# Two-layer pooling and convolution mixer trunk with dense FFN and MoE

A Trainium2 kernel in raw Bass, and a series of changes to it. Each change is traced through the code, then its result is given.

Each of the two layers runs a mixer with a windowed-pool branch and a gated depthwise-convolution branch; layer 0 is followed by a dense FFN and layer 1 by expert passes over selected tokens. Weight blocks stream through six `raw` buffers. Scalar copies each block into `w_hi` and counts `hi_done`, Vector writes the remainder into `w_lo` and counts `lo_done`, and the Tensor engine adds three products per block in `mm3`. The products of the mixers and the dense FFN go to PSUM groups numbered by `GROUP`, six banks in rotation: `mm_done` counts finished groups and `evac` counts groups read out, so both counters stand for a named group only while the engines work in `GROUP` order. The convolution is shared, with tiles 0 and 2 on the Tensor engine through diagonal matrices built by GpSimd and tiles 1 and 3 on Vector.

## The inputs

The reference program's inputs, by name, type and shape:

~~~text
x_prompt: float32 [1, 256, 1024]
x_sample: float32 [8, 8, 1024]
state_pool: float32 [2, 8, 15, 512]
state_conv: float32 [2, 8, 30, 512]
meta_tokens: float32 [16, 1024]
norm1_g: float32 [2, 1024]
w_in: float32 [2, 1024, 1536]
pool_w: float32 [2, 4, 128, 128]
pool_scale: float32 [2, 512]
conv_dw_w: float32 [2, 31, 512]
conv_dw_b: float32 [2, 512]
conv_ln_g: float32 [2, 512]
conv_ln_b: float32 [2, 512]
conv_pw_w: float32 [2, 512, 512]
w_out: float32 [2, 1024, 1024]
norm2_g: float32 [2, 1024]
ffn_w_gate: float32 [1, 1024, 2816]
ffn_w_up: float32 [1, 1024, 2816]
ffn_w_down: float32 [1, 2816, 1024]
router_w: float32 [1, 1024, 8]
moe_w_gate: float32 [1, 8, 1024, 3584]
moe_w_up: float32 [1, 8, 1024, 3584]
moe_w_down: float32 [1, 8, 3584, 1024]
final_norm_g: float32 [1024]
~~~

## The kernel

This version passes the check below. Parts that the changes do not touch are left out, as marked.

~~~python
from contextlib import ExitStack
import concourse.bass as bass
from concourse import mybir
F32 = mybir.dt.float32
F32R = mybir.dt.float32r
I32 = mybir.dt.int32
U32 = mybir.dt.uint32
ALU = mybir.AluOpType
ACT = mybir.ActivationFunctionType
AX_X = mybir.AxisListType.X
ds = bass.ds
P = 128
MM_BANKS = 6
RAW = 6
SPLIT = 3
SLOT = 2048
RSQRT_SEED = float(0x5F3759DF)
def hybrid_trunk(nc, x_prompt, x_sample, state_pool, state_conv, meta_tokens, norm1_g, w_in, pool_w,
                 pool_scale, conv_dw_w, conv_dw_b, conv_ln_g, conv_ln_b, conv_pw_w, w_out, norm2_g,
                 ffn_w_gate, ffn_w_up, ffn_w_down, router_w, moe_w_gate, moe_w_up, moe_w_down,
                 final_norm_g, y_prompt, y_sample, pool_p, conv_p, pool_s, conv_s):
    D = x_prompt.shape[2]
    SEQ, META = x_prompt.shape[1], meta_tokens.shape[0]
    DB, DS = x_sample.shape[0], x_sample.shape[1]
    L = w_in.shape[0]
    PW = state_pool.shape[3]
    CW = state_conv.shape[3]
    PB, CB = state_pool.shape[2], state_conv.shape[2]
    TAPS = conv_dw_w.shape[1]
    FF = ffn_w_gate.shape[2]
    NE = router_w.shape[2]
    EF = moe_w_gate.shape[3]
    KD = D // P
    TP = META + SEQ
    T = TP + DB * DS
    TT = T // 3
    KC = CW // P
    NG = PW // P
    NFT = FF // P
    WINDOWS = [2 << g for g in range(NG)]
    assert (L, KD, KC, NG, T % 3) == (2, 8, 4, 4, 0) and TT <= P
    PSEG, CSEG = PB + TP, CB + TP
    PS1, CS1 = PB + DS, CB + DS
    PEXT, CEXT = PSEG + DB * PS1, CSEG + DB * CS1
    HB = DB // 2
    WIN_ORDER = [2, 4, 3, 5, 0, 1]
    PE_TILES, DVE_TILES = (0, 2), (1, 3)
    DIAG_TAPS = SLOT // P
    DIAG_PARTS = [(0, DIAG_TAPS), (DIAG_TAPS, TAPS)]
    S_DIAG, S_POOL_IN, S_POOL_W, S_PW, S_OUT = 4, 8, 10, 11, 12
    MIX_SLOTS = 16
    DOWN_PARTS = [[6, 6, 5, 5], [6, 6, 5, 5], [8, 8, 6], [8, 8, 6]]
    FFN_BASE = MIX_SLOTS
    N_GU = 2 * (FF // 256)
    DOWN_BASE = FFN_BASE + N_GU
    MIX_BASE = [0, DOWN_BASE + sum(len(x) for x in DOWN_PARTS)]
    MOE_BASE = MIX_BASE[1] + MIX_SLOTS
    NJ = EF // 512
    ES = 6 * NJ
    assert ES % RAW == 0
    NSEL = NE + 6
    def gate_slot(j):
        return 0 if j == 0 else 6 * j - 2
    def up_slot(j):
        return gate_slot(j) + 2
    def down_slot(j):
        return 6 * j + 8 if j < NJ - 1 else 6 * j + 4
    GROUP = {}
    def plan(*names):
        for name in names:
            GROUP[name] = len(GROUP)
    plan(*[("x", k) for k in range(KD)], ("params",))
    for l in range(L):
        plan(*[("win", l, 2 * s + i) for s in WIN_ORDER[:2] for i in (0, 1)])
        plan(("past_pool", l), ("past_conv", l, 0), ("past_conv", l, 1))
        plan(*[("win", l, 2 * s + i) for s in WIN_ORDER[2:4] for i in (0, 1)])
        plan(*[("conv", l, c) for c in PE_TILES])
        plan(*[("win", l, 2 * s + i) for s in WIN_ORDER[4:] for i in (0, 1)])
        plan(*[("pool", l, g) for g in range(NG)], *[("pw", l, m) for m in range(KC)])
        plan(*[("wout", l, m) for m in range(KD)])
        if l == 1:
            plan(*[("htok", t, i) for t in range(3) for i in (0, 1)])
        plan(*[("state", l, i) for i in range(5)])
        if l == 0:
            plan(*[("gu", u, i) for u in range(FF // 256) for i in range(4)])
            plan(*[("down", m) for m in range(KD)])
    N_GROUPS = len(GROUP)
    with ExitStack() as ctx:
        def sem(name):
            return ctx.enter_context(nc.semaphore(name))
        def sb(name, shape, dt=F32, at=ctx):
            return at.enter_context(nc.sbuf_tensor(name, shape, dt))
# ... lines 93 to 102 left out
        state_io = sb("state_io", [DB * PB, 5, 512])
        params = sb("params", [P, 64 + L * KC * TAPS])
        rw = sb("rw", [P, KD, NE])
        rwg = sb("rwg", [P, KD, NE])
        nt = sb("nt", [P, 3, 4])
        NG1, NG2, PSC, DWB, LNG, LNB = 0, 8, 16, 20, 24, 28
        def col(l, which, k):
            c = 32 * l + which + k
            return params[:, c:c + 1]
        def tap(l, c, j):
            at = 64 + (l * KC + c) * TAPS + j
            return params[:, at:at + 1]
# ... lines 115 to 172 left out
        POS = sb("POS", [TT, 3, NSEL], F32, moe)
        GT = sb("GT", [TT, 3, NSEL], F32, moe)
# ... lines 175 to 184 left out
        ps = ctx.enter_context(nc.psum_tensor("ps", [P, 8, 512], F32))
        SUM_BANK = ps[:, 6, 0:T]
        G_, U_, T_, X0, X1, X2 = (ps[:, i, :] for i in (0, 1, 2, 5, 6, 7))
        D_ = ps[:, 3:5, :]
# ... lines 189 to 220 left out
        def h_group(i, k):
            return GROUP[[("x", k), ("wout", 0, k), ("down", k)][i]] + 1
        def token_pieces():
            out = []
            for name, start, n in (("meta", 0, META), ("prompt", META, SEQ), ("sample", TP, DB * DS)):
                at = start
                while at < start + n:
                    m = min(start + n, (at // TT + 1) * TT) - at
                    out.append((at // TT, at % TT, m, name, at - start))
                    at += m
            return out
        PIECES = token_pieces()
        SRC = {"meta": meta_tokens, "prompt": x_prompt[0], "sample": x_sample.rearrange("a b d -> (a b) d")}
        DST = {"prompt": y_prompt[0], "sample": y_sample.rearrange("a b d -> (a b) d")}
        def samples(ap):
            return ap.rearrange("p (b t) -> p b t", b=DB)
        def state_dsts(l):
            return [(pool_s[l].rearrange("b r d -> (b r) d"), DB * PB),
                    (conv_s[l, 0:HB].rearrange("b r d -> (b r) d"), DB * PB),
                    (conv_s[l, HB:DB].rearrange("b r d -> (b r) d"), DB * PB),
                    (pool_p[l, 0], PB), (conv_p[l, 0], CB)]
        SUMS = {name: i for i, name in enumerate(
            [("norm", 0), ("mean", 0), ("var", 0), ("norm", 1), ("norm", 2), ("mean", 1), ("var", 1)])}
        def raw_slot(i):
            return raw[:, i % RAW, :]
        def blk(w, k0, nk, c0, nc_):
            return w[k0 * P:(k0 + nk) * P, c0:c0 + nc_].rearrange("(k p) n -> p k n", p=P), nk, nc_
        def dense_slots():
            out = []
            for l in range(L):
                out += [blk(w_in[l], 0, KD, 256 * s, 256) for s in WIN_ORDER[:4]]
                out += [(("diag", l, c, a), z - a, P) for c in PE_TILES for a, z in DIAG_PARTS]
                out += [blk(w_in[l], 0, KD, 256 * s, 256) for s in WIN_ORDER[4:]]
                out.append((pool_w[l].rearrange("g p n -> p g n"), NG, P))
                out.append(blk(conv_pw_w[l], 0, KC, 0, CW))
                out += [blk(w_out[l], 0, KD, 256 * s, 256) for s in range(4)]
                if l == 0:
                    for u in range(FF // 256):
                        out.append(blk(ffn_w_gate[0], 0, KD, 256 * u, 256))
                        out.append(blk(ffn_w_up[0], 0, KD, 256 * u, 256))
                    for c, parts in enumerate(DOWN_PARTS):
                        k0 = 0
                        for nk in parts:
                            out.append(blk(ffn_w_down[0], k0, nk, 256 * c, 256))
                            k0 += nk
            return out
        SLOTS = dense_slots()
        assert len(SLOTS) == MOE_BASE
        def slot_size(n):
            return SLOTS[n][1] * SLOTS[n][2]
        block = ctx.enter_context(nc.Block())
        @block.sync
        def _(sp):
            def reuse(n):
                sp.wait_ge(lo_done, n - RAW + 1)
            for t, r, m, name, row in PIECES:
                sp.dma_start(x_tok[r:r + m, t, :], SRC[name][row:row + m, :]).then_inc(x_landed, 16)
            for n, (src, nk, ncol) in enumerate(SLOTS):
                if isinstance(src, tuple):
                    continue
# ... lines 281 to 321 left out
        def _(pool):
            step = [0]
            def link(ins):
                step[0] += 1
                ins.then_inc(pool_step, 1)
                pool.wait_ge(pool_step, step[0])
# ... lines 328 to 338 left out
            for t in range(16):
                link(nc.gpsimd.memset(inv_cnt[:, t:t + 1], 1.0 / (t + 1)))
            nc.gpsimd.sem_inc(consts, 1)
            def squares(i):
                if i:
                    pool.wait_ge(sums_done, SUMS[("norm", i - 1)] + 1)
                for k in range(KD):
                    pool.wait_ge(evac, h_group(i, k))
                    if k == 0:
                        link(nc.gpsimd.tensor_tensor(sqs, h[:, 0, :], h[:, 0, :], ALU.mult))
                        continue
                    link(nc.gpsimd.tensor_tensor(sq, h[:, k, :], h[:, k, :], ALU.mult))
                    link(nc.gpsimd.tensor_tensor(sqs, sqs, sq, ALU.add))
                pool.sem_inc(sq_ready, 1)
            def diagonals(l, k):
                n = MIX_BASE[l] + S_DIAG + k
                (_, _, c, a), taps, _ = SLOTS[n]
                if n >= RAW:
                    pool.wait_ge(lo_done, n - RAW + 1)
                at = 64 + (l * KC + c) * TAPS + a
                nc.gpsimd.tensor_tensor(
                    raw[:, n % RAW, 0:taps * P].rearrange("p (k n) -> p k n", k=taps),
                    ident[:].unsqueeze(1).broadcast_to([P, taps, P]),
                    params[:, at:at + taps].unsqueeze(2).broadcast_to([P, taps, P]), ALU.mult
                ).then_inc(landed[n % RAW], 16)
            def mixer_layer(l):
                if l == 0:
                    pool.wait_ge(evac, GROUP[("params",)] + 1)
                else:
                    squares(2)
                pool.dma_start(state_io[:, 0, :], state_pool[l].rearrange("b r d -> (b r) d")
# ... lines 370 to 381 left out
                for g in range(NG):
                    pool.wait_ge(evac, GROUP[("win", l, g)] + 1)
                    src, shift = pool_ext[:, g, :], 1
                    for s in range(g + 1):
# ... lines 386 to 456 left out
            for c in (0, 1):
                link(nc.gpsimd.tensor_scalar(posc[:, :, c, :], posm[:], 1.0 - P * (c + 1), None, ALU.add))
            for i in range(6):
                for src, dst in ((posc, POS), (gates, GT)):
# ... lines 461 to 463 left out
                    fold(prod3, dst[:, :, NE + i])
            link(nc.gpsimd.tensor_scalar(POS[:, :, NE:NSEL], POS[:, :, NE:NSEL], -1.0, None, ALU.add))
            pool.sem_inc(extra_done, 1)
        def dense_used():
            out, n_w = [], 0
            for n in range(MOE_BASE):
                b = next(x for x in (MIX_BASE[1], FFN_BASE, 0) if n >= x)
                if b == FFN_BASE and n >= DOWN_BASE:
                    ends = [sum(len(x) for x in DOWN_PARTS[:c + 1]) - 1 for c in range(4)]
                    if n - DOWN_BASE in ends:
                        out.append((mm_done, GROUP[("down", 2 * ends.index(n - DOWN_BASE) + 1)] + 1))
                    else:
                        n_w += 1
                        out.append((w_used, n_w))
                elif b == FFN_BASE:
                    u, i = divmod(n - b, 2)
                    out.append((mm_done, GROUP[("gu", u, 2 * i + 1)] + 1))
                else:
                    l, i = MIX_BASE.index(b), n - b
                    if S_DIAG <= i < S_POOL_IN and (i - S_DIAG) % 2 == 0:
                        n_w += 1
                        out.append((w_used, n_w))
                        continue
                    last = (("win", l, 2 * WIN_ORDER[i] + 1) if i < S_DIAG else
                            ("conv", l, PE_TILES[(i - S_DIAG) // 2]) if i < S_POOL_IN else
                            ("win", l, 2 * WIN_ORDER[i - S_POOL_IN + 4] + 1) if i < S_POOL_W else
                            ("pool", l, NG - 1) if i == S_POOL_W else
                            ("pw", l, KC - 1) if i == S_PW else ("wout", l, 2 * (i - S_OUT) + 1))
                    out.append((mm_done, GROUP[last] + 1))
            return out, n_w
        DENSE_USED, W_BASE = dense_used()
        PASS_USED = [None] * ES
        for j in range(NJ):
            PASS_USED[gate_slot(j) + 1] = (g_done, NJ, j + 1)
            PASS_USED[up_slot(j) + 1] = (u_done, NJ, j + 1)
        PASS_USED[down_slot(NJ - 1) + 1] = (d_done, 1, 2)
        W_PASS = PASS_USED.count(None)
        N_W = 0
        for i in range(ES):
            if PASS_USED[i] is None:
                N_W += 1
                PASS_USED[i] = (w_used, W_PASS, W_BASE + N_W)
        def wait_used_dense(eng, n):
            s, v = DENSE_USED[n]
            eng.wait_ge(s, v)
        def wait_used_pass(eng, p, i):
            s, per, v = PASS_USED[i % ES]
            if i < 0:
                v -= per
            eng.wait_ge(s, p * per + v)
        def parts(n, size=SLOT):
            return raw[:, n % RAW, 0:size], w_hi[:, n % SPLIT, 0:size], w_lo[:, n % SPLIT, 0:size]
# ... lines 516 to 521 left out
        def split_lo_dense(dve, n):
            r, hi, lo = parts(n, slot_size(n))
            dve.wait_ge(hi_done, n + 1)
            nc.vector.tensor_tensor(lo, r, hi.bitcast(F32), ALU.subtract).then_inc(lo_done, 1)
# ... lines 526 to 531 left out
        def split_lo_pass(dve, p, i):
            r, hi, lo = parts(MOE_BASE + i)
            dve.wait_ge(hi_done, p * ES + (MOE_BASE + i + 1))
            nc.vector.tensor_tensor(lo, r, hi.bitcast(F32), ALU.subtract).then_inc(lo_done, 1)
        def splitter(eng, split):
            at = [0]
            def to(n):
                while at[0] <= min(n, MOE_BASE - 1):
                    split(eng, at[0])
                    at[0] += 1
            return to, at
        FU = FF // 256
        LOOPS = FU // 3
        GU0 = GROUP[("gu", 0, 0)]
        def gu_bank(uu, x):
            return ps[:, (GU0 + 4 * uu + x) % MM_BANKS, 0:T]
        def split_hi_gu(act, i, s):
            r, hi, _ = parts(FFN_BASE + s)
            act.wait_ge(landed[(FFN_BASE + s) % RAW], i * 16 + 16 * ((FFN_BASE + s) // RAW + 1))
            act.wait_ge(mm_done, i * 12 + (GU0 + 2 * (s - SPLIT + 1)))
            nc.scalar.activation(hi, r, ACT.Copy).then_inc(hi_done, 1)
        def split_lo_gu(dve, i, s):
            r, hi, lo = parts(FFN_BASE + s)
            dve.wait_ge(hi_done, i * 6 + (FFN_BASE + s + 1))
            nc.vector.tensor_tensor(lo, r, hi.bitcast(F32), ALU.subtract).then_inc(lo_done, 1)
        @block.scalar
        def _(act):
            split_to, split_at = splitter(act, split_hi_dense)
            step = [0]
            for l in range(L):
                for at, n, w in ((NG1, 8, norm1_g), (NG2, 8, norm2_g), (PSC, 4, pool_scale), (DWB, 4, conv_dw_b),
                                 (LNG, 4, conv_ln_g), (LNB, 4, conv_ln_b)):
                    act.dma_start(par_rows[32 * l + at:32 * l + at + n, :], w[l].rearrange("(k p) -> k p", p=P)
                                  ).then_inc(par_landed, 16)
                act.dma_start(dw_rows[:, l, :], conv_dw_w[l]).then_inc(par_landed, 16)
# ... lines 567 to 574 left out
            def mixer_layer(l):
                b = MIX_BASE[l]
                x_hi_parts(2 * l, l, NG1)
                split_to(b + 2)
                for half in (0, 1):
                    split_to(b + 3 + 2 * half)
                    for i in (0, 1):
                        c = 2 * half + i
                        act.wait_ge(z_scaled, KC * l + c + 1)
                        nc.scalar.activation(z[:, 2 + i, :], z[:, 2 + i, :], ACT.Tanh, scale=0.5
                                             ).then_inc(tanh_done, 1)
                    act.wait_ge(v_done, 8 * l + 4 * half + 2)
                    act.wait_ge(ext_zero, l + 1)
                    act.wait_ge(evac, GROUP[("past_conv", l, half)] + 1)
                    nc.scalar.activation(e_hi[:, half, :], conv_ext[:, PE_TILES[half], :], ACT.Copy
                                         ).then_inc(e_hi_done, 1)
                for i in range(S_DIAG + 2, S_PW + 2):
                    split_to(b + i)
                for g in range(NG):
                    if g == 0:
                        act.wait_ge(mm_done, GROUP[("win", l, 2 * WIN_ORDER[-1] + 1)] + 1)
                    act.wait_ge(pooled, NG * l + g + 1)
                    nc.scalar.activation(x_hi[:, 4 + g, :], y_pool[:, g, :], ACT.Copy).then_inc(pooled_hi, 1)
                for g in range(NG):
                    act.wait_ge(mm_done, GROUP[("pool", l, g)] + 1)
                    nc.scalar.activation(m_hi[:, g, :], ps[:, GROUP[("pool", l, g)] % MM_BANKS, 0:T], ACT.Copy,
                                         scale=col(l, PSC, g)).then_inc(m_hi_done, 1)
                split_to(b + S_PW + 2)
                for c in range(KC):
                    act.wait_ge(ln_centred, KC * l + c + 1)
                    nc.scalar.activation(z[:, c, :], y[:, c, :], ACT.Square).then_inc(ln_sq, 1)
                for c in range(KC):
                    act.wait_ge(ln_scaled, KC * l + c + 1)
                    step[0] += 1
                    nc.scalar.activation(z[:, c, :], y[:, c, :], ACT.Silu, scale=col(l, LNG, c), bias=col(l, LNB, c)
                                         ).then_inc(act_step, 1)
                    act.wait_ge(act_step, step[0])
                    nc.scalar.activation(x_hi[:, c, :], z[:, c, :], ACT.Copy).then_inc(ln_act, 1)
                for m in range(KC):
                    act.wait_ge(mm_done, GROUP[("pw", l, m)] + 1)
                    nc.scalar.activation(m_hi[:, NG + m, :], ps[:, GROUP[("pw", l, m)] % MM_BANKS, 0:T], ACT.Copy
                                         ).then_inc(m_hi_done, 1)
                for s in range(4):
                    split_to(b + S_OUT + 2 + s)
            split_to(1)
            mixer_layer(0)
            x_hi_parts(1, 0, NG2)
            def gate_up(i, uu, split):
                u = i * 3 + uu
                split(2 * uu + 2)
                for x in (0, 1):
                    act.wait_ge(gate_scaled, u * 2 + (x + 1))
                    nc.scalar.activation(gs[:, x, :], gs[:, x, :], ACT.Silu).then_inc(silu_done, 1)
                split(2 * uu + 3)
                for x in (0, 1):
                    act.wait_ge(f_ready, u * 2 + (x + 1))
                    nc.scalar.activation(f_hi[:, ds(u * 2 + x, 1), :], us[:, x:x + 1, :], ACT.Copy
                                         ).then_inc(f_hi_done, 1)
# ... lines 633 to 639 left out
            mixer_layer(1)
            def token_squares(ready, done):
                for t in range(3):
                    ready(t)
                    nc.scalar.activation(hn[:, t, :], yt[:, t, :], ACT.Square, accum_out=nt[0:TT, t, 3:4]
                                         ).then_inc(done, 1)
            token_squares(lambda t: act.wait_ge(evac, GROUP[("htok", t, 1)] + 1), hn_sq)
            act.wait_ge(tok_rstd, 1)
            for t in range(3):
# ... lines 649 to 654 left out
            def gathered_hi(p):
                act.wait_ge(gather_done, p + 1)
                for i, x in enumerate((X0, X1)):
                    nc.scalar.activation(xg_hi[:, 4 * i:4 * i + 4, :], x.rearrange("p (k s) -> p k s", k=4), ACT.Copy
                                         ).then_inc(xg_hi_done, 1)
# ... lines 660 to 695 left out
            out_hi(n_pass)
            token_squares(lambda t: act.wait_ge(comb_read, n_pass * 6 + (2 * t + 3)), fin_sq)
        @block.vector
        def _(dve):
            split_to, split_at = splitter(dve, split_lo_dense)
            step = [0]
            def link(ins):
                step[0] += 1
                ins.then_inc(dve_step, 1)
                dve.wait_ge(dve_step, step[0])
            def bank(name):
                return ps[:, GROUP[name] % MM_BANKS, :]
            def made(name):
                dve.wait_ge(mm_done, GROUP[name] + 1)
# ... lines 710 to 716 left out
            def rstd_from_sum(name, n, eps):
                dve.wait_ge(sums_done, SUMS[name] + 1)
                link(nc.vector.tensor_scalar(nrm_a, SUM_BANK, 1.0 / n, eps, ALU.mult, ALU.add))
                dve.sem_inc(sums_read, 1)
                rsqrt(nrm_a, rstd[:], nrm_t)
# ... lines 722 to 735 left out
            for k in range(KD):
                nc.vector.tensor_scalar(rwg[:, k, :], rw[:, k, :], col(1, NG2, k), None, ALU.mult).then_inc(rwg_done, 1)
            def mixer_layer(l):
                b = MIX_BASE[l]
                def conv(taps):
                    for j in taps:
                        for c in DVE_TILES:
                            for src, dst in (
                                    (conv_ext[:, c, j:j + TP], y[:, c, 0:TP]),
                                    (samples(conv_ext[:, c, CSEG:CEXT])[:, :, j:j + DS], samples(y[:, c, TP:T]))):
                                if j == 0:
                                    ins = nc.vector.tensor_scalar(dst, src, tap(l, c, 0), col(l, DWB, c), ALU.mult, ALU.add)
                                else:
                                    dve.wait_ge(conv_step, conv_n[0] - 2 * len(DVE_TILES) + 1)
                                    ins = nc.vector.scalar_tensor_tensor(dst, src, tap(l, c, j), dst, ALU.mult, ALU.add)
                                ins.then_inc(conv_step, 1)
                                conv_n[0] += 1
# ... lines 753 to 755 left out
                for half in (0, 1):
# ... lines 757 to 783 left out
                    for i in (0, 1):
                        c = 2 * half + i
                        dve.wait_ge(tanh_done, KC * l + c + 1)
                        nc.vector.scalar_tensor_tensor(conv_ext[:, c, CB:CSEG], z[:, 2 + i, 0:TP], 1.0, z[:, i, 0:TP],
                                                       ALU.add, ALU.mult).then_inc(v_done, 1)
                        nc.vector.scalar_tensor_tensor(samples(conv_ext[:, c, CSEG:CEXT])[:, :, CB:CS1],
                                                       samples(z[:, 2 + i, TP:T]), 1.0, samples(z[:, i, TP:T]),
                                                       ALU.add, ALU.mult).then_inc(v_done, 1)
                    dve.wait_ge(v_done, 8 * l + 4 * (half + 1))
                    dve.wait_ge(e_hi_done, 2 * l + half + 1)
                    nc.vector.tensor_tensor(e_lo[:, half, :], conv_ext[:, PE_TILES[half], :], e_hi[:, half, :].bitcast(F32),
                                            ALU.subtract).then_inc(e_lo_done, 1)
                def pool_in(s):
                    for i in (0, 1):
                        g = 2 * WIN_ORDER[s] + i
                        made(("win", l, g))
                        link(nc.vector.tensor_tensor(pool_ext[:, g, PB:PSEG], bank(("win", l, g))[:, 0:TP],
                                                     rstd[:, 0:TP], ALU.mult))
                        nc.vector.tensor_tensor(samples(pool_ext[:, g, PSEG:PEXT])[:, :, PB:PS1],
                                                samples(bank(("win", l, g))[:, TP:T]), samples(rstd[:, TP:T]),
                                                ALU.mult).then_inc(evac, 1)
                def conv_from_pe(c):
                    made(("conv", l, c))
                    link(nc.vector.tensor_scalar(y[:, c, :], bank(("conv", l, c))[:, 0:T], col(l, DWB, c), None, ALU.add))
                    dve.sem_inc(evac, 1)
                pieces = [(range(0, 5), None), (range(5, 10), lambda: conv_from_pe(PE_TILES[0])),
                          (range(10, 15), None), (range(15, 20), lambda: conv_from_pe(PE_TILES[1])),
                          (range(20, 25), lambda: pool_in(4)), (range(25, TAPS), lambda: pool_in(5))]
                for i, (taps, then) in enumerate(pieces):
                    split_to(b + S_DIAG + 2 + i)
                    conv(taps)
                    if then:
                        then()
                split_to(b + S_PW + 1)
                dve.wait_ge(conv_step, conv_n[0])
                dve.sem_inc(y_ready, 1)
                dve.wait_ge(sums_done, SUMS[("mean", l)] + 1)
                for c in range(KC):
                    nc.vector.scalar_tensor_tensor(y[:, c, :], SUM_BANK, -1.0 / CW, y[:, c, :], ALU.mult, ALU.add
                                                   ).then_inc(ln_centred, 1)
                dve.wait_ge(ln_centred, KC * (l + 1))
                dve.sem_inc(sums_read, 1)
                for g in range(NG):
                    name = ("pool", l, g)
                    dve.wait_ge(m_hi_done, KD * l + g + 1)
                    nc.vector.scalar_tensor_tensor(m_lo[:, g, :], bank(name)[:, 0:T], col(l, PSC, g),
                                                   m_hi[:, g, :].bitcast(F32), ALU.mult, ALU.subtract).then_inc(evac, 1)
                split_to(b + S_PW + 2)
                rstd_from_sum(("var", l), CW, 1e-5)
                for c in range(KC):
# ... lines 834 to 843 left out
                for s in range(4):
                    split_to(b + S_OUT + 2 + s)
                    for i in (0, 1):
                        name = ("wout", l, 2 * s + i)
                        made(name)
                        hh = h[:, 2 * s + i, :]
                        nc.vector.tensor_tensor(hh, hh, bank(name)[:, 0:T], ALU.add).then_inc(evac, 1)
                if l == 1:
                    for t in range(3):
# ... lines 853 to 864 left out
            def gate_up(i, uu, split):
                u = i * 3 + uu
                split(2 * uu + 2)
                for x in (0, 1):
                    dve.wait_ge(mm_done, u * 4 + (GU0 + x + 1))
                    nc.vector.tensor_tensor(gs[:, x, :], gu_bank(uu, x), rstd[:], ALU.mult).then_inc(gate_scaled, 1)
                dve.wait_ge(gate_scaled, u * 2 + 2)
                dve.sem_inc(evac, 2)
                split(2 * uu + 3)
                for x in (0, 1):
                    dve.wait_ge(mm_done, u * 4 + (GU0 + x + 3))
                    nc.vector.tensor_tensor(us[:, x, :], gu_bank(uu, 2 + x), rstd[:], ALU.mult).then_inc(evac, 1)
                dve.wait_ge(evac, u * 4 + (GU0 + 4))
                for x in (0, 1):
                    dve.wait_ge(silu_done, u * 2 + (x + 1))
                    nc.vector.tensor_tensor(us[:, x, :], us[:, x, :], gs[:, x, :], ALU.mult).then_inc(f_ready, 1)
                for x in (0, 1):
                    dve.wait_ge(f_hi_done, u * 2 + (x + 1))
                    nc.vector.tensor_tensor(f_lo[:, ds(u * 2 + x, 1), :], us[:, x:x + 1, :],
                                            f_hi[:, ds(u * 2 + x, 1), :].bitcast(F32), ALU.subtract
                                            ).then_inc(f_lo_done, 1)
# ... lines 886 to 892 left out
            for c, ks in enumerate(DOWN_PARTS):
# ... lines 894 to 896 left out
                for i in (0, 1):
                    name = ("down", 2 * c + i)
                    made(name)
                    hh = h[:, 2 * c + i, :]
                    nc.vector.tensor_tensor(hh, hh, bank(name)[:, 0:T], ALU.add).then_inc(evac, 1)
            mixer_layer(1)
            def rstd_tokens():
                link(nc.vector.tensor_scalar(nt[0:TT, :, 0], nt[0:TT, :, 3], 1.0 / D, 1e-6, ALU.mult, ALU.add))
                rsqrt(nt[0:TT, :, 0], nt[0:TT, :, 1], nt[0:TT, :, 2])
            def over_experts(ap):
                return ap.unsqueeze(2).broadcast_to([TT, 3, NE])
# ... lines 908 to 928 left out
            link(nc.vector.tensor_tensor(hot2[:], experts, over_experts(top_f[:, :, 1]), ALU.is_equal))
            nc.vector.tensor_tensor(hot[:], hot1[:], hot2[:], ALU.add).then_inc(hot_done, 1)
            dve.wait_ge(hot_done, 1)
            dve.wait_ge(exp_done, 1)
# ... lines 933 to 943 left out
            def select(p):
                for t in range(3):
                    nc.vector.tensor_scalar(sel[:, t, :], iota_slot[0:TT, :], POS[:, t, ds(p, 1)], None, ALU.is_equal
                                            ).then_inc(sel_ready, 1)
# ... lines 948 to 964 left out
            def gathered_lo(p):
                for i, x in enumerate((X0, X1)):
                    dve.wait_ge(xg_hi_done, p * 2 + (i + 1))
                    nc.vector.tensor_tensor(xg_lo[:, 4 * i:4 * i + 4, :], x.rearrange("p (k s) -> p k s", k=4),
                                            xg_hi[:, 4 * i:4 * i + 4, :].bitcast(F32), ALU.subtract).then_inc(xg_lo_done, 1)
# ... lines 970 to 975 left out
            def add_outputs(p, parts_):
                for i in parts_:
                    t, half = divmod(i, 2)
                    dve.wait_ge(comb_done, p * 6 + (i + 1))
                    cols = yt[:, t, 512 * half:512 * (half + 1)]
                    nc.vector.tensor_tensor(cols, cols, (X0, X1, X2)[i % 3][0:TT, :], ALU.add).then_inc(comb_read, 1)
            def expert_pass(p):
                def after(i):
# ... lines 984 to 1027 left out
        def _(pe):
            def bank(name):
                return ps[:, GROUP[name] % MM_BANKS, :]
            def group(name):
                q = GROUP[name]
                if q >= MM_BANKS:
                    pe.wait_ge(evac, q - MM_BANKS + 1)
                return ps[:, q % MM_BANKS, :]
            def mm3(out, a_hi, a_lo, b_hi, b_lo, start, stop):
                nc.tensor.matmul(out, a_hi, b_hi, start=start, stop=False)
                nc.tensor.matmul(out, a_hi, b_lo, start=False, stop=False)
                return nc.tensor.matmul(out, a_lo, b_hi, start=False, stop=stop)
            def dense_slot(n, ncol):
                size = slot_size(n)
                _, hi, lo = parts(n, size)
                return (x.rearrange("p (k n) -> p k n", n=ncol) for x in (hi, lo))
            def sums(name, rhs, ready, count):
                i = SUMS[name]
                if i:
                    pe.wait_ge(sums_read, i)
                for c, x in enumerate(rhs):
                    pe.wait_ge(ready, count(c))
                    ins = nc.tensor.matmul(SUM_BANK, ones[:], x, start=(c == 0), stop=(c == len(rhs) - 1))
                ins.then_inc(sums_done, 1)
            pe.wait_ge(consts, 1)
            pe.wait_ge(x_landed, 16 * len(PIECES))
            for k in range(KD):
                out = group(("x", k))
# ... lines 1056 to 1061 left out
            for l in range(L):
                for c in range(KC):
                    o = 64 + (l * KC + c) * TAPS
                    ins = nc.tensor.transpose(out[:, o:o + TAPS], dw_rows[:, l, P * c:P * (c + 1)], ident[0:TAPS, 0:TAPS])
            ins.then_inc(mm_done, 1)
            def project(name_of, n, i, ncol, k_ready):
                out = group(name_of)
                hi, lo = dense_slot(n, ncol)
                nk = slot_size(n) // ncol
                for k in range(nk):
                    if k_ready:
                        k_ready(k)
                    cols = slice(P * i, P * (i + 1))
                    ins = mm3(out[:, 0:T], hi[:, k, cols], lo[:, k, cols], x_hi[:, k, :], x_lo[:, k, :],
                              k == 0, k == nk - 1)
                ins.then_inc(mm_done, 1)
            def split_ready(n):
                pe.wait_ge(lo_done, n + 1)
            def mixer_layer(l):
                b = MIX_BASE[l]
                def w_in_slot(s):
                    at = b + (s if s < S_DIAG else S_POOL_IN + s - S_DIAG)
                    split_ready(at)
                    for i in (0, 1):
                        ready = (lambda k: pe.wait_ge(x_lo_done, KD * 2 * l + k + 1)) if s == 0 and i == 0 else None
                        project(("win", l, 2 * WIN_ORDER[s] + i), at, i, 256, ready)
                w_in_slot(0)
                w_in_slot(1)
                sums(("norm", 2 * l), [sqs], sq_ready, lambda c: 2 * l + 1)
                pe.wait_ge(past_landed, 16 * 3 * (l + 1))
                n_rows = DB * PB
                out = group(("past_pool", l))
                for g in range(NG):
                    ins = nc.tensor.transpose(out[:, n_rows * g:n_rows * (g + 1)], state_io[:, 0, P * g:P * (g + 1)],
                                              ident[0:n_rows, 0:n_rows])
                ins.then_inc(mm_done, 1)
                for i in (0, 1):
                    out = group(("past_conv", l, i))
                    for c in (0, 1):
                        for hb in (0, 1):
                            at = n_rows * (2 * c + hb)
                            ins = nc.tensor.transpose(out[:, at:at + n_rows],
                                                      state_io[:, 1 + hb, P * (2 * i + c):P * (2 * i + c + 1)],
                                                      ident[0:n_rows, 0:n_rows])
                    ins.then_inc(mm_done, 1)
                w_in_slot(2)
                w_in_slot(3)
                for half, c in enumerate(PE_TILES):
                    out = group(("conv", l, c))
                    pe.wait_ge(e_lo_done, 2 * l + half + 1)
                    for k, (first, end) in enumerate(DIAG_PARTS):
                        n = b + S_DIAG + 2 * half + k
                        split_ready(n)
                        hi, lo = dense_slot(n, P)
                        for j in range(first, end):
                            for pr in (True, False):
                                def shifted(e):
                                    return e[:, half, j:j + TP] if pr else samples(e[:, half, CSEG:CEXT])[:, :, j:j + DS]
                                o = out[:, 0:TP] if pr else samples(out[:, TP:T])
                                ins = mm3(o, hi[:, j - first, :], lo[:, j - first, :], shifted(e_hi), shifted(e_lo),
                                          j == 0 and pr, j == TAPS - 1 and not pr)
                        ins.then_inc(mm_done if k else w_used, 1)
                w_in_slot(4)
                w_in_slot(5)
                split_ready(b + S_POOL_W)
                for g in range(NG):
                    out = group(("pool", l, g))
                    hi, lo = dense_slot(b + S_POOL_W, P)
                    pe.wait_ge(pooled_lo, NG * l + g + 1)
                    mm3(out[:, 0:T], hi[:, g, :], lo[:, g, :], x_hi[:, 4 + g, :], x_lo[:, 4 + g, :], True, True
                        ).then_inc(mm_done, 1)
                sums(("mean", l), [y[:, c, :] for c in range(KC)], y_ready, lambda c: l + 1)
                sums(("var", l), [z[:, c, :] for c in range(KC)], ln_sq, lambda c: KC * l + c + 1)
                split_ready(b + S_PW)
                for m in range(KC):
                    ready = (lambda k: pe.wait_ge(ln_lo, KC * l + k + 1)) if m == 0 else None
                    project(("pw", l, m), b + S_PW, m, CW, ready)
                pe.wait_ge(evac, GROUP[("pw", l, KC - 1)] + 1)
                for s in range(4):
                    split_ready(b + S_OUT + s)
                    hi, lo = dense_slot(b + S_OUT + s, 256)
                    for i in (0, 1):
                        out = group(("wout", l, 2 * s + i))
# ... lines 1145 to 1165 left out
                pe.wait_ge(packed, l + 1)
                srcs = [lambda g: z[:, g, 0:DB * PB],
                        lambda g: y[:, g, 0:HB * CB],
                        lambda g: y[:, g, HB * CB:DB * CB],
                        lambda g: pool_ext[:, g, PSEG - PB:PSEG],
                        lambda g: conv_ext[:, g, CSEG - CB:CSEG]]
                for i, (_, rows) in enumerate(state_dsts(l)):
                    out = group(("state", l, i))
                    for g in range(NG):
                        ins = nc.tensor.transpose(out[0:rows, P * g:P * (g + 1)], srcs[i](g), ident[:])
                    ins.then_inc(mm_done, 1)
            mixer_layer(0)
            sums(("norm", 1), [sqs], sq_ready, lambda c: 2)
            pe.wait_ge(x_lo_done, KD * 2)
            def gate_up(i, uu):
                u = i * 3 + uu
                for s in (0, 1):
                    pe.wait_ge(lo_done, u * 2 + (FFN_BASE + s + 1))
                    hi, lo = dense_slot(FFN_BASE + 2 * uu + s, 256)
                    for x in (0, 1):
                        pe.wait_ge(evac, u * 4 + (GU0 + 2 * s + x - MM_BANKS + 1))
                        for k in range(KD):
                            cols = slice(P * x, P * (x + 1))
                            ins = mm3(gu_bank(uu, 2 * s + x), hi[:, k, cols], lo[:, k, cols], x_hi[:, k, :], x_lo[:, k, :],
                                      k == 0, k == KD - 1)
                        ins.then_inc(mm_done, 1)
# ... lines 1192 to 1196 left out
            n = DOWN_BASE
            for c, ks in enumerate(DOWN_PARTS):
                outs = [group(("down", 2 * c + i)) for i in (0, 1)]
                k0 = 0
                for part, nk in enumerate(ks):
                    split_ready(n)
                    hi, lo = dense_slot(n, 256)
                    pe.wait_ge(f_lo_done, min(k0 + nk, NFT))
# ... lines 1205 to 1243 left out
            def expert_pass(p):
                def hidden(j, slot0, out, done):
                    for half in (0, 1):
# ... lines 1247 to 1249 left out
                        for k in range(4):
                            kk = 4 * half + k
                            ins = mm3(out, xg_hi[:, kk, :], xg_lo[:, kk, :], hi[:, k, :], lo[:, k, :], kk == 0, kk == 7)
                        ins.then_inc(done if half else w_used, 1)
                def down(j):
                    pe.wait_ge(ft_lo_done, p * NJ + (j + 2))
                    if j == 0:
                        pe.wait_ge(o_lo_done, p * 2 + 2)
                    for half in (0, 1):
# ... lines 1259 to 1261 left out
                        for k in range(2):
                            for d in (0, 1):
                                cols = slice(512 * d, 512 * (d + 1))
                                kk = 2 * half + k
                                ins = mm3(D_[:, d, :], ft_hi[:, kk, :], ft_lo[:, kk, :], hi[:, k, cols], lo[:, k, cols],
                                          j == 0 and kk == 0, j == NJ - 1 and kk == 3)
                        ins.then_inc(d_done if j == NJ - 1 and half else w_used, 1)
                pe.wait_ge(xg_lo_done, p * 2 + 2)
                for j in range(NJ):
# ... lines 1271 to 1307 left out
_INS = ['x_prompt', 'x_sample', 'state_pool', 'state_conv', 'meta_tokens', 'norm1_g', 'w_in', 'pool_w', 'pool_scale',
        'conv_dw_w', 'conv_dw_b', 'conv_ln_g', 'conv_ln_b', 'conv_pw_w', 'w_out', 'norm2_g', 'ffn_w_gate', 'ffn_w_up',
        'ffn_w_down', 'router_w', 'moe_w_gate', 'moe_w_up', 'moe_w_down', 'final_norm_g']
def kernel(**inputs):
# ... lines 1312 to 1317 left out
    for name in _INS:
        a = _np.ascontiguousarray(inputs[name])
        arrays[f"in_{name}_dram"] = a
        args.append(nc.dram_tensor(f"in_{name}_dram", a.shape, _mybir.dt.from_np(a.dtype), kind="ExternalInput").ap())
# ... lines 1322 to 1326 left out
    for i, shape in enumerate(outs):
        args.append(nc.dram_tensor(f"out_{i}_dram", tuple(shape), _mybir.dt.float32, kind="ExternalOutput").ap())
# ... lines 1329 to 1332 left out
~~~

## The check

Each version is built for the chip and then run in the instruction-level simulator with its race detector on. The run must end, and the outputs must be finite and agree with the reference within bounds. A version can fail by a data race (a PSUM bank conflict among them), a semaphore race, a deadlock, NaN or inf, wrong values, a read of memory that it has not written, or a refusal by the build. The simulator fills memory that was never written with NaN and refuses most reads of bytes that still belong to an earlier tile.

## Change 1, to the kernel above

~~~diff
--- before.py
+++ after.py
@@ -806,14 +806,15 @@
                     made(("conv", l, c))
                     link(nc.vector.tensor_scalar(y[:, c, :], bank(("conv", l, c))[:, 0:T], col(l, DWB, c), None, ALU.add))
                     dve.sem_inc(evac, 1)
-                pieces = [(range(0, 5), None), (range(5, 10), lambda: conv_from_pe(PE_TILES[0])),
-                          (range(10, 15), None), (range(15, 20), lambda: conv_from_pe(PE_TILES[1])),
-                          (range(20, 25), lambda: pool_in(4)), (range(25, TAPS), lambda: pool_in(5))]
-                for i, (taps, then) in enumerate(pieces):
+                for p in (4, 5):
+                    split_to(b + p + 2)
+                    pool_in(p)
+                n_pieces = 2 * len(DIAG_PARTS)
+                for i in range(n_pieces):
                     split_to(b + S_DIAG + 2 + i)
-                    conv(taps)
-                    if then:
-                        then()
+                    conv(range(TAPS * i // n_pieces, TAPS * (i + 1) // n_pieces))
+                    if i % 2:
+                        conv_from_pe(PE_TILES[i // 2])
                 split_to(b + S_PW + 1)
                 dve.wait_ge(conv_step, conv_n[0])
                 dve.sem_inc(y_ready, 1)
~~~

The change moves both `pool_in` calls on the Vector engine ahead of the convolution taps and regroups the taps into four pieces. Two things are to be checked: whether the `lo` halves of the slots from `S_POOL_IN` are split before `pool_in` waits on `mm_done` for their products, and whether Vector's `evac` increments come in the order of `GROUP` that their waiters assume.

In layer 0 `b` is 0 and `S_POOL_IN` is 8, so `w_in_slot(4)` and `w_in_slot(5)` read slots 8 and 9 and need `lo_done` at 9 and 10. The new loop calls `split_to(b + p + 2)`, which for `p = 4` ends at slot 6. Vector therefore enters `pool_in(4)` with `lo_done` at 7, and `made(("win", l, g))` there asks for `mm_done` at `GROUP[("win", 0, 0)] + 1`, which is 23.

`GROUP` gives the two `conv` groups 20 and 21, and Tensor runs both before `w_in_slot(4)`. The second one, tile 2, uses slots 6 and 7, and its `split_ready(n)` for slot 7 waits for `lo_done` 8. Only Vector's split of slot 7 raises that, at `p = 5`, behind `pool_in(4)`. `mm_done` stays at 21: Vector waits for Tensor and Tensor for Vector.

The `evac` order holds a second fault. The 21st increment would come from group 22, while `group(("pool", l, g))`, number 26, takes 21 to mean that conv group 20 has left bank 2. Tensor stops before it gets there.

Verdict: it deadlocks.

Result: the version deadlocked.

~~~text
DeadlockException: Deadlock detected!
simulate(): machine quiescent with 58 timeline(s) still parked — deadlock:
  core 0 I-1514: parked on SemWait { wait: SyncWait { sync_type: semaphore, id: 109, ant_name: Some("mm_done"), wait_mode: sem_ge_imm, wait_value: Some(22), wait_reg: None }, receive_overhead_ns: 8 }
  core 0 I-1516: parked on DeviceAcquire { device: Engine { engine: Activation, component: WAIT_STAGE }, role: OTHER, parts: DeviceParts { mask: 65535, mode: 0 } }
  core 0 I-2690: parked on SemWait { wait: SyncWait { sync_type: semaphore, id: 109, ant_name: Some("mm_done"), wait_mode: sem_ge_imm, wait_value: Some(23), wait_reg: None }, receive_overhead_ns: 7 }
  core 0 I-2692: parked on DeviceAcquire { device: Engine { engine: DVE, component: WAIT_STAGE }, role: OTHER, parts: DeviceParts { mask: 65535, mode: 0 } }
[cut]
~~~

## Change 2, to the kernel above

~~~diff
--- before.py
+++ after.py
@@ -47,7 +47,7 @@
     PE_TILES, DVE_TILES = (0, 2), (1, 3)
     DIAG_TAPS = SLOT // P
     DIAG_PARTS = [(0, DIAG_TAPS), (DIAG_TAPS, TAPS)]
-    S_DIAG, S_POOL_IN, S_POOL_W, S_PW, S_OUT = 4, 8, 10, 11, 12
+    S_DIAG, S_POOL_W, S_PW, S_OUT = 6, 10, 11, 12
     MIX_SLOTS = 16
     DOWN_PARTS = [[6, 6, 5, 5], [6, 6, 5, 5], [8, 8, 6], [8, 8, 6]]
     FFN_BASE = MIX_SLOTS
@@ -73,9 +73,8 @@
     for l in range(L):
         plan(*[("win", l, 2 * s + i) for s in WIN_ORDER[:2] for i in (0, 1)])
         plan(("past_pool", l), ("past_conv", l, 0), ("past_conv", l, 1))
-        plan(*[("win", l, 2 * s + i) for s in WIN_ORDER[2:4] for i in (0, 1)])
+        plan(*[("win", l, 2 * s + i) for s in WIN_ORDER[2:] for i in (0, 1)])
         plan(*[("conv", l, c) for c in PE_TILES])
-        plan(*[("win", l, 2 * s + i) for s in WIN_ORDER[4:] for i in (0, 1)])
         plan(*[("pool", l, g) for g in range(NG)], *[("pw", l, m) for m in range(KC)])
         plan(*[("wout", l, m) for m in range(KD)])
         if l == 1:
@@ -248,9 +247,8 @@
         def dense_slots():
             out = []
             for l in range(L):
-                out += [blk(w_in[l], 0, KD, 256 * s, 256) for s in WIN_ORDER[:4]]
+                out += [blk(w_in[l], 0, KD, 256 * s, 256) for s in WIN_ORDER]
                 out += [(("diag", l, c, a), z - a, P) for c in PE_TILES for a, z in DIAG_PARTS]
-                out += [blk(w_in[l], 0, KD, 256 * s, 256) for s in WIN_ORDER[4:]]
                 out.append((pool_w[l].rearrange("g p n -> p g n"), NG, P))
                 out.append(blk(conv_pw_w[l], 0, KC, 0, CW))
                 out += [blk(w_out[l], 0, KD, 256 * s, 256) for s in range(4)]
@@ -480,13 +478,12 @@
                     out.append((mm_done, GROUP[("gu", u, 2 * i + 1)] + 1))
                 else:
                     l, i = MIX_BASE.index(b), n - b
-                    if S_DIAG <= i < S_POOL_IN and (i - S_DIAG) % 2 == 0:
+                    if S_DIAG <= i < S_POOL_W and (i - S_DIAG) % 2 == 0:
                         n_w += 1
                         out.append((w_used, n_w))
                         continue
                     last = (("win", l, 2 * WIN_ORDER[i] + 1) if i < S_DIAG else
-                            ("conv", l, PE_TILES[(i - S_DIAG) // 2]) if i < S_POOL_IN else
-                            ("win", l, 2 * WIN_ORDER[i - S_POOL_IN + 4] + 1) if i < S_POOL_W else
+                            ("conv", l, PE_TILES[(i - S_DIAG) // 2]) if i < S_POOL_W else
                             ("pool", l, NG - 1) if i == S_POOL_W else
                             ("pw", l, KC - 1) if i == S_PW else ("wout", l, 2 * (i - S_OUT) + 1))
                     out.append((mm_done, GROUP[last] + 1))
@@ -588,13 +585,15 @@
                     act.wait_ge(evac, GROUP[("past_conv", l, half)] + 1)
                     nc.scalar.activation(e_hi[:, half, :], conv_ext[:, PE_TILES[half], :], ACT.Copy
                                          ).then_inc(e_hi_done, 1)
-                for i in range(S_DIAG + 2, S_PW + 2):
+                for i in range(S_DIAG, S_DIAG + 4):
                     split_to(b + i)
                 for g in range(NG):
                     if g == 0:
                         act.wait_ge(mm_done, GROUP[("win", l, 2 * WIN_ORDER[-1] + 1)] + 1)
                     act.wait_ge(pooled, NG * l + g + 1)
                     nc.scalar.activation(x_hi[:, 4 + g, :], y_pool[:, g, :], ACT.Copy).then_inc(pooled_hi, 1)
+                for i in range(S_POOL_W, S_PW + 2):
+                    split_to(b + i)
                 for g in range(NG):
                     act.wait_ge(mm_done, GROUP[("pool", l, g)] + 1)
                     nc.scalar.activation(m_hi[:, g, :], ps[:, GROUP[("pool", l, g)] % MM_BANKS, 0:T], ACT.Copy,
@@ -806,14 +805,15 @@
                     made(("conv", l, c))
                     link(nc.vector.tensor_scalar(y[:, c, :], bank(("conv", l, c))[:, 0:T], col(l, DWB, c), None, ALU.add))
                     dve.sem_inc(evac, 1)
-                pieces = [(range(0, 5), None), (range(5, 10), lambda: conv_from_pe(PE_TILES[0])),
-                          (range(10, 15), None), (range(15, 20), lambda: conv_from_pe(PE_TILES[1])),
-                          (range(20, 25), lambda: pool_in(4)), (range(25, TAPS), lambda: pool_in(5))]
-                for i, (taps, then) in enumerate(pieces):
+                for p in (4, 5):
+                    split_to(b + p + 2)
+                    pool_in(p)
+                n_pieces = 2 * len(DIAG_PARTS)
+                for i in range(n_pieces):
                     split_to(b + S_DIAG + 2 + i)
-                    conv(taps)
-                    if then:
-                        then()
+                    conv(range(TAPS * i // n_pieces, TAPS * (i + 1) // n_pieces))
+                    if i % 2:
+                        conv_from_pe(PE_TILES[i // 2])
                 split_to(b + S_PW + 1)
                 dve.wait_ge(conv_step, conv_n[0])
                 dve.sem_inc(y_ready, 1)
@@ -1080,11 +1080,10 @@
             def mixer_layer(l):
                 b = MIX_BASE[l]
                 def w_in_slot(s):
-                    at = b + (s if s < S_DIAG else S_POOL_IN + s - S_DIAG)
-                    split_ready(at)
+                    split_ready(b + s)
                     for i in (0, 1):
                         ready = (lambda k: pe.wait_ge(x_lo_done, KD * 2 * l + k + 1)) if s == 0 and i == 0 else None
-                        project(("win", l, 2 * WIN_ORDER[s] + i), at, i, 256, ready)
+                        project(("win", l, 2 * WIN_ORDER[s] + i), b + s, i, 256, ready)
                 w_in_slot(0)
                 w_in_slot(1)
                 sums(("norm", 2 * l), [sqs], sq_ready, lambda c: 2 * l + 1)
@@ -1104,8 +1103,8 @@
                                                       state_io[:, 1 + hb, P * (2 * i + c):P * (2 * i + c + 1)],
                                                       ident[0:n_rows, 0:n_rows])
                     ins.then_inc(mm_done, 1)
-                w_in_slot(2)
-                w_in_slot(3)
+                for s in range(2, S_DIAG):
+                    w_in_slot(s)
                 for half, c in enumerate(PE_TILES):
                     out = group(("conv", l, c))
                     pe.wait_ge(e_lo_done, 2 * l + half + 1)
@@ -1121,8 +1120,6 @@
                                 ins = mm3(o, hi[:, j - first, :], lo[:, j - first, :], shifted(e_hi), shifted(e_lo),
                                           j == 0 and pr, j == TAPS - 1 and not pr)
                         ins.then_inc(mm_done if k else w_used, 1)
-                w_in_slot(4)
-                w_in_slot(5)
                 split_ready(b + S_POOL_W)
                 for g in range(NG):
                     out = group(("pool", l, g))
~~~

The change places the last two `w_in` slots and their groups before the diagonal slots, and reorders the Tensor, Vector and Scalar streams to suit. Two things are to be checked: whether the order in `GROUP` agrees with every `mm_done` and `evac` increment, and whether Scalar can wait on `pooled` before splitting slot `S_POOL_W` with every engine's waits still satisfiable.

`GROUP` now gives layer 0 the groups 16 to 23 for `WIN_ORDER[2:]`, 24 and 25 for `conv`, and 26 to 29 for `pool`. Tensor runs `w_in_slot(s)` for 2 to 5, then the two conv tiles, then the pool groups. Vector evacuates 20 and 21 in `pool_in(4)`, 22 and 23 in `pool_in(5)`, 24 and 25 in `conv_from_pe`, and 26 on in the `m_lo` loop. Both counters follow `GROUP`, so GpSimd's `evac` waits of 21 to 24 each name their own group.

Scalar splits slots 6 to 9, waits for `pooled` 1 to 4, then splits 10 to 12. Vector's `split_to(b + p + 2)` reaches slot 6 before `pool_in(4)`, past slots 4 and 5 that Tensor needs for groups 20 to 23. Slot 9 shares a `w_hi` buffer with slot 6, whose `lo` is split by then, so tile 0 can use it and raise `w_used`.

Vector first asks for slot 10 at `i = 2`. By then `evac` has passed 24, so GpSimd can finish `pooled`, Scalar can go on to slot 10, whose `w_hi` buffer tile 0 has left with slot 7, and none of these waits closes a circle.

Verdict: it passes the check.

Result: the version passed the check.

## Change 3, on top of change 2

~~~diff
--- before.py
+++ after.py
@@ -73,8 +73,9 @@
     for l in range(L):
         plan(*[("win", l, 2 * s + i) for s in WIN_ORDER[:2] for i in (0, 1)])
         plan(("past_pool", l), ("past_conv", l, 0), ("past_conv", l, 1))
-        plan(*[("win", l, 2 * s + i) for s in WIN_ORDER[2:] for i in (0, 1)])
+        plan(*[("win", l, 2 * s + i) for s in WIN_ORDER[2:4] for i in (0, 1)])
         plan(*[("conv", l, c) for c in PE_TILES])
+        plan(*[("win", l, 2 * s + i) for s in WIN_ORDER[4:] for i in (0, 1)])
         plan(*[("pool", l, g) for g in range(NG)], *[("pw", l, m) for m in range(KC)])
         plan(*[("wout", l, m) for m in range(KD)])
         if l == 1:
~~~

The change numbers the two `conv` groups in `GROUP` before the last four `win` groups, leaving the slots and engine streams as they are. Two things are to be checked: whether the `evac` count awaited in `group` shows that the named bank has been read, and whether the `mm_done` thresholds in `made` and `DENSE_USED` match the order in which the Tensor engine finishes groups.

`GROUP` now numbers `conv` 20 and 21 and the last four `win` groups 22 to 25, while Tensor still runs those `win` groups first. The `evac` counts that `group` awaits for 20 to 25 are 15 to 20, which stand for groups 14 to 19, so these banks are free. The pool group 26 would wait for 21 as the reading of conv group 20 in bank 2, though the 21st increment is `pool_in(4)` reading group 22. That fault lies further on than Tensor gets.

After groups 0 to 19 `mm_done` is 20. Tensor's four `win` products bring it to 24, and conv tile 0, from slots 6 and 7, to 25. Vector's `made` for `("win", 0, 0)` to `("win", 0, 3)` asks for 23, 24, 25 and 26, so the last one needs conv tile 2.

Tile 2 begins with slot 8, whose `split_ready(n)` waits for `lo_done` 9. Vector has split through slot 7 by `split_to(b + p + 2)`, and slot 8 comes only in the tap loop, behind `pool_in(5)`. Vector waits for `mm_done` 26, Tensor for `lo_done` 9, and both stop.

Verdict: it deadlocks.

Result: the version deadlocked.

~~~text
DeadlockException: Deadlock detected!
simulate(): machine quiescent with 59 timeline(s) still parked — deadlock:
  core 0 I-1508: parked on SemWait { wait: SyncWait { sync_type: semaphore, id: 109, ant_name: Some("mm_done"), wait_mode: sem_ge_imm, wait_value: Some(26), wait_reg: None }, receive_overhead_ns: 8 }
  core 0 I-1510: parked on DeviceAcquire { device: Engine { engine: Activation, component: WAIT_STAGE }, role: OTHER, parts: DeviceParts { mask: 65535, mode: 0 } }
  core 0 I-2704: parked on SemWait { wait: SyncWait { sync_type: semaphore, id: 109, ant_name: Some("mm_done"), wait_mode: sem_ge_imm, wait_value: Some(26), wait_reg: None }, receive_overhead_ns: 7 }
  core 0 I-2706: parked on DeviceAcquire { device: Engine { engine: DVE, component: WAIT_STAGE }, role: OTHER, parts: DeviceParts { mask: 65535, mode: 0 } }
[cut]
~~~

## Change 4, on top of change 2

~~~diff
--- before.py
+++ after.py
@@ -805,15 +805,14 @@
                     made(("conv", l, c))
                     link(nc.vector.tensor_scalar(y[:, c, :], bank(("conv", l, c))[:, 0:T], col(l, DWB, c), None, ALU.add))
                     dve.sem_inc(evac, 1)
-                for p in (4, 5):
-                    split_to(b + p + 2)
-                    pool_in(p)
-                n_pieces = 2 * len(DIAG_PARTS)
-                for i in range(n_pieces):
+                pieces = [(range(0, 5), None), (range(5, 10), lambda: conv_from_pe(PE_TILES[0])),
+                          (range(10, 15), None), (range(15, 20), lambda: conv_from_pe(PE_TILES[1])),
+                          (range(20, 25), lambda: pool_in(4)), (range(25, TAPS), lambda: pool_in(5))]
+                for i, (taps, then) in enumerate(pieces):
                     split_to(b + S_DIAG + 2 + i)
-                    conv(range(TAPS * i // n_pieces, TAPS * (i + 1) // n_pieces))
-                    if i % 2:
-                        conv_from_pe(PE_TILES[i // 2])
+                    conv(taps)
+                    if then:
+                        then()
                 split_to(b + S_PW + 1)
                 dve.wait_ge(conv_step, conv_n[0])
                 dve.sem_inc(y_ready, 1)
~~~

The change gives the Vector engine six tap pieces again, with `conv_from_pe` run before both `pool_in` calls. Two things are to be checked: whether each `evac` threshold derived from `GROUP` is reached only after the named group's own evacuation, and whether Scalar can raise `hi_done` for slot `S_POOL_W` by the time Vector's `split_to` waits for it.

In the version it starts from, `GROUP` numbers the layer 0 `win` groups that feed `pool_ext` 20 to 23 and the `conv` groups 24 and 25. GpSimd waits `pool.wait_ge(evac, GROUP[("win", l, g)] + 1)`, which is 21 for `g = 0`, and then takes `pool_ext[:, g, :]` as its source. Groups 0 to 19 bring `evac` to 20.

Vector's piece `i = 1` now ends in `conv_from_pe(PE_TILES[0])`. Its `made` needs `mm_done` 25, which Tensor reaches with slots 6 and 7 that Vector has split, and `dve.sem_inc(evac, 1)` makes the count 21. GpSimd goes on, but `pool_in(4)`, which writes columns `PB:PSEG` and the sample columns of `pool_ext`, stands behind piece `i = 4`. GpSimd reads columns of `pool_ext` that nothing has written.

At `i = 2` `split_to` needs `hi_done` for slot 10, which Scalar splits only after `pooled` reaches 4. GpSimd's `g = 1` needs `evac` 22, from Vector's piece `i = 3`. That would be a deadlock, but GpSimd's read at `g = 0` comes while it can still run.

Verdict: it reads memory that it has not written, or goes out of bounds.

Result: the version read memory that it had not written, or went out of bounds.

~~~text
RuntimeError: Attempt to read data for sbuf tensor pool_ext (id: 27) accessed memory that's partially uninitialized
~~~
